# Four-layer trunk: window pooling, attention, gated convolution and feed-forward layers

A Trainium2 kernel in raw Bass, and a series of changes to it. Each change is traced through the code, then its result is given.

The kernel runs five instruction streams over one token block, ordered by hand-placed semaphores. The sync queue loads weight tiles into the four slots of `m.w_raw`; the scalar engine copies each tile to `m.w_hi` and raises `hi_ready`, the vector engine stores the remainder in `m.w_lo` and raises `lo_ready`, and the tensor engine raises `tile_used` after its matmuls. A slot is reloaded only after `free` has seen the `lo_ready` count of the tile that held it four tiles earlier. The hidden state `m.h` is updated by the vector engine, which counts its blocks in `h_ready`, and the scalar engine's squares for the norms are counted in `square_ready`. The relative-position table is expanded by gpsimd in `m.rel`, written to the DRAM tensor `rel_dram` and gathered with a skewed pitch into `m.bias`.

## The inputs

The reference program's inputs, by name, type and shape:

~~~text
x: float32 [1, 512, 1024]
meta_tokens: float32 [16, 1024]
norm_mix_g: float32 [4, 1024]
norm_ffn_g: float32 [4, 1024]
final_norm_g: float32 [1024]
rel_bias_table: float32 [32, 8]
pool_w: float32 [2, 4, 256, 256]
pool_b: float32 [2, 1024]
pool_scale: float32 [2, 1024]
attn_w_qkv: float32 [1, 1024, 3072]
attn_w_o: float32 [1, 1024, 1024]
attn_lambda_q1: float32 [1, 64]
attn_lambda_k1: float32 [1, 64]
attn_lambda_q2: float32 [1, 64]
attn_lambda_k2: float32 [1, 64]
attn_subln_g: float32 [1, 128]
conv_w_in: float32 [1, 1024, 2048]
conv_b_in: float32 [1, 2048]
conv_dw_w: float32 [1, 31, 1024]
conv_dw_b: float32 [1, 1024]
conv_ln_g: float32 [1, 1024]
conv_ln_b: float32 [1, 1024]
conv_w_out: float32 [1, 1024, 1024]
conv_b_out: float32 [1, 1024]
ffn_w_gate: float32 [4, 1024, 2816]
ffn_w_up: float32 [4, 1024, 2816]
ffn_w_down: float32 [4, 2816, 1024]
~~~

## The kernel

This version passes the check below. Parts that the changes do not touch are left out, as marked.

~~~python
import math
from contextlib import ExitStack
import numpy as np
import concourse.bass as bass
from concourse import mybir
F32 = mybir.dt.float32
F32R = mybir.dt.float32r
I32 = mybir.dt.int32
ALU = mybir.AluOpType
ACT = mybir.ActivationFunctionType
ds = bass.ds
P = 128
D = 1024
SEQ = 512
META = 16
TOK = META + SEQ
HALF = TOK // 2
NB = D // P
PAIRS = NB // 2
NF = 2816 // P
HEADS = 8
HEAD_DIM = 64
BUCKETS = 32
MAX_DIST = 128
CHUNK = 64
TAPS = 31
TENSOR_TAPS = 13
UPAD = TAPS - 1
WINDOWS = (2, 4, 8, 16)
PADW = META + TOK
QT = SEQ // P
RMS_EPS, LN_EPS, SUBLN_EPS = 1e-6, 1e-5, 1e-5
LAM_INIT = 0.8 - 0.6 * math.exp(-0.3 * 1)
SLOT = 1024
SLOTS = 4
DOWN_SPLIT = (6, 6, 5, 5)
MASKED = -1e30
LOWEST = -3e38
RSQRT_SEED = 0x5F3759DF
REL0 = -(TOK - 1)
REL_N = P - REL0
REL_PITCH = 656
# ... lines 43 to 45 left out
ROWS = 64
(R_POOL0, R_FFN0, R_ATTN, R_FFN1, R_CONV, R_LN, R_FFN2, R_POOL3, R_FFN3, R_FINAL) = range(10)
SUMS_OF_PAIRS = (R_POOL0, R_LN)
SUMS_OF_SQUARES = (R_FFN0, R_FFN3)
(H_IN, H_POOL0, H_FFN0, H_ATTN, H_FFN1, H_CONV, H_FFN2, H_POOL3, H_FFN3) = range(9)
(Y_POOL0, Y_FFN0, Y_ATTN, Y_FFN1, Y_CONV, Y_FFN2, Y_POOL3, Y_FFN3) = range(8)
POOL_ORDER = (3, 0, 1, 2)
def t5_bucket(rel):
    half, exact = BUCKETS // 2, BUCKETS // 4
    n = abs(rel)
    if n >= exact:
        ratio = np.log(np.float32(n) / np.float32(exact)) / np.float32(math.log(MAX_DIST / exact))
        n = min(exact + int(np.float32(ratio * np.float32(half - exact))), half - 1)
    return n + (half if rel > 0 else 0)
def bucket_runs():
    runs = []
# ... lines 62 to 68 left out
def plan():
    cols, first = [], {}
    def phase(name, sizes):
        first[name] = len(cols)
        cols.extend(sizes)
        assert len(cols) % SLOTS == 0
    for layer in range(4):
        if layer in (0, 3):
# ... lines 77 to 84 left out
        phase(f"down{layer}", [n * P for n in DOWN_SPLIT] * NB)
    return cols, first
class Placer:
    def __init__(self, nc, offset, end):
        self.nc, self.offset, self.end = nc, offset, end
# ... lines 90 to 94 left out
class Memory:
    def __init__(self, nc, ctx):
# ... lines 97 to 99 left out
        ctx.enter_context(nc.sbuf_tensor("arena", [P, words], F32))
# ... lines 101 to 130 left out
        self.table = new("table", [HEADS, BUCKETS])
        self.rel = new("rel", [HEADS, REL_PITCH])
        self.x_square = new("x_square", [P, NB * TOK])
        self.pool_z = new("pool_z", [P, 2, PADW])
        self.pool_s0 = new("pool_s0", [P, 2, PADW])
# ... lines 136 to 185 left out
        self.cv_sig = new("cv_sig", [P, TOK])
        self.cv_u = new("cv_u", [P, UPAD + TOK])
        self.cv_odd = new("cv_odd", [P, TOK])
        self.cv = new("cv", [P, NB * TOK])
        self.cv_sum = new("cv_sum", [P, TOK])
        self.cv_mean = new("cv_mean", [P, TOK])
        self.cv_square = new("cv_square", [P, NB * TOK])
        self.u_hi = new("u_hi", [P, 2, UPAD + TOK], F32R)
        self.u_lo = new("u_lo", [P, 2, UPAD + TOK], F32R)
        self.vec_hi = new("vec_hi", [P, NB * ROWS], F32R)
        self.vec_lo = new("vec_lo", [P, NB * ROWS], F32R)
        conv_at = new.offset
        self.cv_hi = new("cv_hi", [P, NB * TOK], F32R)
        self.cv_lo = new("cv_lo", [P, NB * TOK], F32R)
        new = Placer(nc, conv_at, new.offset)
        self.tap_hi = new("tap_hi", [P, 2, TENSOR_TAPS, P], F32R)
        self.tap_lo = new("tap_lo", [P, 2, TENSOR_TAPS, P], F32R)
        new = Placer(nc, y_at, end)
        self.out_rows = new("out_rows", [P, QT, D])
        self.gain_rows = new("gain_rows", [P, D])
class Semaphores:
    def __init__(self, sem):
        self.x_in = sem("x_in")
        self.vec_in = sem("vec_in")
        self.lam_in = sem("lam_in")
        self.table_in = sem("table_in")
        self.rel_out = sem("rel_out")
        self.bias_in = sem("bias_in")
        self.gain_in = sem("gain_in")
        self.out_done = sem("out_done")
        self.vec_zeroed = sem("vec_zeroed")
        self.vec_ready = sem("vec_ready")
        self.consts_ready = sem("consts_ready")
        self.rel_ready = sem("rel_ready")
        self.rows_turned = sem("rows_turned")
        self.lam_sums = sem("lam_sums")
        self.lam_exps = sem("lam_exps")
        self.hi_ready = sem("hi_ready")
        self.lo_ready = sem("lo_ready")
        self.tile_used = sem("tile_used")
        self.h_ready = sem("h_ready")
        self.sumsq_ready = sem("sumsq_ready")
        self.token_sums = sem("token_sums")
        self.diag_ready = sem("diag_ready")
        self.rstd_sums = sem("rstd_sums")
        self.rstd_ready = sem("rstd_ready")
        self.y_hi_ready = sem("y_hi_ready")
        self.y_ready = sem("y_ready")
        self.gate_ready = sem("gate_ready")
        self.pairs_read = sem("pairs_read")
        self.silu_ready = sem("silu_ready")
        self.hid_ready = sem("hid_ready")
        self.hid_hi_ready = sem("hid_hi_ready")
# ... lines 239 to 277 left out
        self.out_turned = sem("out_turned")
        self.out_ready = sem("out_ready")
def wait(eng, sem, value):
    if not (isinstance(value, int) and value <= 0):
        eng.wait_ge(sem, value)
def pool_sums(r):
    return sum(x not in SUMS_OF_PAIRS for x in range(r))
def squares_before(r):
    return NB * sum(x in SUMS_OF_PAIRS + SUMS_OF_SQUARES for x in range(r))
def turn_number(h, what):
    if isinstance(h, int) and h == 1:
        return {"v": 0, "w01": 1, "w2": 2}[what]
    if isinstance(h, int) and h == HEADS + 1:
        return 5 * h - 7 + {"w3": 0, "o": 1}[what]
    return h * 5 + ({"w3": 0, "v": 1, "o": 2, "w01": 3, "w2": 4}[what] - 7)
def wt_at(j):
    return P * (j * (j + 1) // 2)
def trunk(nc, a, out):
    cols, first = plan()
    tiles = len(cols)
    ctx = ExitStack()
    with ctx:
        m = Memory(nc, ctx)
        s = Semaphores(lambda name: ctx.enter_context(nc.semaphore(name)))
        raw_in = [ctx.enter_context(nc.semaphore(f"raw_in{i}")) for i in range(SLOTS)]
        ps = ctx.enter_context(nc.psum_tensor("ps", [P, 8, 512], F32))
        rel_dram = nc.dram_tensor("rel_scratch", [HEADS, P, REL_PITCH], F32, kind="Internal").ap()
        def vec_col(row, block):
            return m.vec[:, ds(block * ROWS + row, 1)]
        def blk(t, d, t0=0, n=TOK):
            return t[:, ds(d * TOK + t0, n)]
        def halves(ap, half=HALF):
            return ap if half == SEQ else ap.rearrange("p (b n) -> p b n", b=2)
        def banks(b, half):
            return ps[:, b, 0:SEQ] if half == SEQ else ps[:, b:b + 2, 0:half]
        block = ctx.enter_context(nc.Block())
        @block.sync
        def _(sp):
            for i in range(QT):
                sp.dma_start(m.x_rows[:, i, :], a["x"][0, i * P:(i + 1) * P, :]).then_inc(s.x_in, 16)
            sp.dma_start(m.meta_rows[:, :], a["meta_tokens"]).then_inc(s.x_in, 16)
            sp.wait_ge(s.vec_zeroed, 1)
            for row, name in ((ROW_MIX, "norm_mix_g"), (ROW_FFN, "norm_ffn_g"), (ROW_POOL_B, "pool_b"),
                              (ROW_POOL_S, "pool_scale"), (ROW_DWB, "conv_dw_b"), (ROW_LNG, "conv_ln_g"),
                              (ROW_LNB, "conv_ln_b"), (ROW_CONV_OUT, "conv_b_out")):
                n = a[name].shape[0]
                sp.dma_start(m.vec_rows[row:row + n, :], a[name]).then_inc(s.vec_in, 16)
            sp.dma_start(m.vec_rows[ROW_CONV_IN:ROW_CONV_IN + 2, :],
                         a["conv_b_in"].rearrange("o (r n) -> (o r) n", r=2)).then_inc(s.vec_in, 16)
            sp.dma_start(m.vec_rows[ROW_DW:ROW_DW + TAPS, :], a["conv_dw_w"][0]).then_inc(s.vec_in, 16)
            sp.dma_start(m.vec_rows[ROW_SUBLN:ROW_SUBLN + 1, 0:P], a["attn_subln_g"]).then_inc(s.vec_in, 16)
            def load(off, i, per, src, at_col, width):
                slot = off % SLOTS
                sp.dma_start(m.w_raw[:, slot, at_col:at_col + width].rearrange("p (k c) -> p k c", k=src.shape[1]),
                             src).then_inc(raw_in[slot], 16)
            def free(off, i, per):
                if off >= SLOTS:
                    sp.wait_ge(s.lo_ready, off + i * per - SLOTS + 1)
            def columns(w, rows0, n_rows, c):
                return w[rows0:rows0 + n_rows, ds(c, P)].rearrange("(k p) c -> p k c", p=P)
            def load_pool(name, j):
                for n, g in enumerate(POOL_ORDER):
                    free(first[name] + n, 0, 0)
                    load(first[name] + n, 0, 0, a["pool_w"][j, g].rearrange("(k p) c -> p k c", p=P), 0, 512)
            def load_pairs(name, w0, w1, n):
                t0 = first[name]
                with sp.Fori(0, n // 2) as i:
                    for c in range(4):
                        free(t0 + c, i, 4)
                        load(t0 + c, i, 4, columns((w0, w1)[c % 2], 0, D, i * (2 * P) + (c // 2) * P), 0, SLOT)
            def load_out(name, w, split, per_round):
                t0 = first[name]
                per = per_round * len(split)
                with sp.Fori(0, NB // per_round) as i:
                    for c in range(per):
                        k0, n = sum(split[:c % len(split)]), split[c % len(split)]
                        free(t0 + c, i, per)
                        load(t0 + c, i, per, columns(w, k0 * P, n * P, i * (per_round * P) + (c // len(split)) * P),
                             0, n * P)
            def load_ffn(layer):
                load_pairs(f"up{layer}", a["ffn_w_gate"][layer], a["ffn_w_up"][layer], NF)
                load_out(f"down{layer}", a["ffn_w_down"][layer], DOWN_SPLIT, 2)
            load_pool("pool0", 0)
            for n, name in enumerate(("attn_lambda_q1", "attn_lambda_k1", "attn_lambda_q2", "attn_lambda_k2")):
                sp.dma_start(m.lam_rows[:, n, :], a[name].to_broadcast([P, HEAD_DIM])).then_inc(s.lam_in, 16)
            with nc.allow_non_contiguous_dma(reason="256 values, once"):
                sp.dma_start(m.table[:, :], a["rel_bias_table"].rearrange("b h -> h b")).then_inc(s.table_in, 16)
            sp.wait_ge(s.rel_ready, 1)
            sp.dma_start(rel_dram, m.rel[:, :].rearrange("h (o n) -> h o n", o=1).to_broadcast([HEADS, P, REL_PITCH]))\
                .then_inc(s.rel_out, 16)
            sp.wait_ge(s.rel_out, 16)
            load_ffn(0)
            t0 = first["attn"]
            w = a["attn_w_qkv"][0]
            with sp.Fori(0, HEADS) as i:
                for c, (k0, n, c0) in enumerate(((0, 8, 0), (0, 8, D), (0, 4, 2 * D), (4, 4, 2 * D))):
                    free(t0 + c, i, 4)
                    load(t0 + c, i, 4, columns(w, k0 * P, n * P, i * P + c0), 0, n * P)
            load_out("attn_out", a["attn_w_o"][0], (8,), 4)
            load_ffn(1)
            w = a["conv_w_in"][0]
            load_pairs("conv_in", w[:, 0:D], w[:, D:2 * D], NB)
            load_out("conv_out", a["conv_w_out"][0], (8,), 4)
            load_ffn(2)
            load_pool("pool3", 1)
            load_ffn(3)
            sp.wait_ge(s.tile_used, tiles)
            sp.dma_start(m.gain_rows[:, :], a["final_norm_g"].rearrange("(o n) -> o n", o=1).to_broadcast([P, D]))\
                .then_inc(s.gain_in, 16)
            for i in range(QT):
                sp.wait_ge(s.out_ready, i + 1)
                sp.dma_start(out[0, i * P:(i + 1) * P, :], m.out_rows[:, i, :]).then_inc(s.out_done, 16)
            sp.wait_ge(s.out_done, 16 * QT)
        @block.gpsimd
        def _(pool):
            pool.memset(m.vec_rows[:, :], 0.0).then_inc(s.vec_zeroed, 1)
            pool.memset(m.ident[:, :], 0.0)
# ... lines 395 to 403 left out
            def sum_squares(r, hn):
# ... lines 405 to 408 left out
                with pool.Fori(0, NB) as d:
                    if r in SUMS_OF_SQUARES:
                        pool.wait_ge(s.square_ready, d + (squares_before(r) + 1))
                        square = blk(m.x_square, d)
                    else:
                        pool.wait_ge(s.h_ready, d + (NB * hn + 1))
                        pool.tensor_tensor(m.square[:, :], blk(m.h, d), blk(m.h, d), ALU.mult)
                        pool.drain()
# ... lines 417 to 431 left out
            pool.wait_ge(s.table_in, 16)
            pool.memset(m.rel[:, REL_N:], 0.0)
            for i0, n, b in bucket_runs():
                last = pool.tensor_copy(m.rel[:, i0:i0 + n], m.table[:, b:b + 1].to_broadcast([HEADS, n]))
            pool.drain().then_inc(s.rel_ready, 1)
            sum_windows(0)
            sum_squares(R_FFN0, H_POOL0)
            sum_squares(R_ATTN, H_FFN0)
            pool.wait_ge(s.tile_used, first["attn"])
            pool.wait_ge(s.rel_out, 16)
            pool.dma_start(m.bias[:, :].rearrange("p (h n) -> p h n", h=HEADS),
                           bass.AP(rel_dram.tensor, -REL0 - BIAS0, [[REL_PITCH - 1, P], [P * REL_PITCH, HEADS], [1, TOK]]))\
                .then_inc(s.bias_in, 16)
            pool.memset(m.weights_meta[:, :], 0.0)
# ... lines 446 to 452 left out
            def scale_rows(hd):
# ... lines 454 to 466 left out
                pool.tensor_tensor(m.o_rows[:, :, :], m.o_rows[:, :, :],
                                   r.rearrange("p (j o) -> p j o", o=1).to_broadcast([P, 5, P]), ALU.mult)\
                    .then_inc(s.o_scaled, 1)
            with pool.Fori(1, HEADS) as hd:
# ... lines 471 to 493 left out
        def _(pe):
# ... lines 495 to 501 left out
            def operand(t, k, t0, half):
                return lambda hf: t[:, k * TOK + t0 + hf * half:k * TOK + t0 + (hf + 1) * half]
# ... lines 504 to 522 left out
            def pool_layer(name, which, r, yn, hn):
                pe.wait_ge(s.h_ready, NB * hn)
                if r in SUMS_OF_PAIRS:
                    sum_squares(r, m.x_square)
                else:
                    sum_tokens(r)
                for n, g in enumerate(POOL_ORDER):
                    t = first[name] + n
                    pe.wait_ge(s.lo_ready, t + 1)
                    pe.wait_ge(s.y_ready, NB * yn + 2 * g + 2)
                    if n == 1:
                        pe.wait_ge(s.rstd_ready, r + 1)
                    if n >= 2:
                        pe.wait_ge(s.pool_read, 4 * which + n - 1)
                    for mo in range(2):
                        for k in range(2):
                            mm = chunk(4 * (n % 2) + 2 * mo, HALF, t % SLOTS, k * 2 * P + mo * P,
                                       operand(m.y_hi, 2 * g + k, 0, HALF), operand(m.y_lo, 2 * g + k, 0, HALF),
                                       k == 0, k == 1)
                    mm.then_inc(s.tile_used, 1)
                    if n == 0:
                        spread_rstd(r)
# ... lines 545 to 554 left out
            def pair_layer(name, n, e0, r, yn, hn, t0, half, conv=False):
# ... lines 556 to 568 left out
                def pairs(i, head, pars=range(2)):
                    for par in pars:
# ... lines 571 to 573 left out
                        elif head:
                            pe.wait_ge(s.h_ready, NB * hn + 7 + par)
                        else:
                            pe.wait_ge(s.pairs_read, i * 2 + (e0 + par - 1))
                        for c in range(2):
# ... lines 579 to 592 left out
                            if head and par == 0:
                                if c == 0:
                                    pe.wait_ge(s.h_ready, NB * (hn + 1))
                                    sum_tokens(r)
                                else:
# ... lines 598 to 609 left out
            def out_layer(name, hn, x_hi, x_lo, split, per_round, ready, ready0, entry, t0=0, half=HALF):
                tile0 = first[name]
                per = per_round * len(split)
                def round_of(i, head):
                    for g in range(per_round):
# ... lines 615 to 617 left out
                        else:
                            pe.wait_ge(s.h_ready, i * per_round + (NB * hn + g - 1))
                        k = 0
                        for c, n in enumerate(split):
# ... lines 622 to 633 left out
            def ffn(layer, r, yn, hn, t0=0, half=HALF):
                e0 = NF * layer + (NB if layer >= 2 else 0)
                pair_layer(f"up{layer}", NF, e0, r, yn, hn, t0, half)
                out_layer(f"down{layer}", hn + 1, m.hid_hi, m.hid_lo, DOWN_SPLIT, 2, s.hidden_ready, NF * layer,
                          [(s.pairs_read, e0 + NF - 1), (s.pairs_read, e0 + NF)], t0, half)
            def project(h, c, k0, k1):
                head = isinstance(h, int) and h == 0
                tile0 = first["attn"]
                if k0 == 0:
                    if head and c == 0:
                        pe.wait_ge(s.h_ready, NB * H_FFN0 + 7)
                    elif c == 2:
                        pe.wait_ge(s.qkv_read, h * 3 + 1)
# ... lines 647 to 698 left out
            def banks67_free(h, what):
                wait(pe, s.turned_lo, turn_number(h, what))
            def attn_out(g, k):
                tile = first["attn_out"] + g
                if k == 0:
# ... lines 704 to 710 left out
                    elif g >= 4:
                        pe.wait_ge(s.h_ready, NB * H_ATTN + g - 3)
                pe.wait_ge(s.turned_lo, turn_number(k + 2, "o") + 1)
                mm = chunk(2 * (g % 4), HALF, tile % SLOTS, k * P, operand(m.o_hi, k, 0, HALF),
# ... lines 715 to 717 left out
            def attention_step(h, proj, mid, old):
# ... lines 719 to 739 left out
                if proj:
                    project(h, 0, 4, 8)
                    if isinstance(h, int) and h == 0:
                        pe.wait_ge(s.h_ready, NB * (H_FFN0 + 1))
                        sum_tokens(R_ATTN)
                if old:
# ... lines 746 to 804 left out
            for d in range(NB):
                wait(pe, s.h_ready, d - 5)
                for i in range(QT):
                    mm = pe.transpose(ps[:, d % 6, i * P:(i + 1) * P], m.x_rows[:, i, d * P:(d + 1) * P],
# ... lines 809 to 842 left out
            ffn(3, R_FFN3, Y_FFN3, H_POOL3, META, SEQ)
            pe.wait_ge(s.h_ready, NB * (H_FFN3 + 1))
            for i in range(QT):
                if i == 3:
# ... lines 847 to 854 left out
        def ahead(name, n_groups, per_group, rounds):
            t0 = first[name]
            def tiles_of(last, g):
                shift = (rounds - 1) * (n_groups // rounds) * per_group if last else 0
                base = t0 + 2 + g * per_group
                return [(base + c, cols[base + c + shift] if base + c + shift < tiles else 0)
                        for c in range(per_group)]
            return tiles_of
        @block.scalar
        def _(act):
            def split_hi(t, i, per, n):
                if n == 0:
                    return
                slot = t % SLOTS
                act.wait_ge(raw_in[slot], (i * (per // SLOTS) + (t // SLOTS + 1)) * 16)
                if t >= SLOTS:
                    act.wait_ge(s.tile_used, i * per + (t - SLOTS + 1))
                act.activation(m.w_hi[:, slot, 0:n], m.w_raw[:, slot, 0:n], ACT.Copy).then_inc(s.hi_ready, 1)
            def y_hi(d, hn, yn, row, t0, n):
                act.wait_ge(s.h_ready, d + (NB * hn + 1))
                act.activation(blk(m.y_hi, d, t0, n), blk(m.h, d, t0, n), ACT.Copy, scale=vec_col(row, d))\
                   .then_inc(s.y_hi_ready, 1)
            def squares(ready, ready0, src, square):
                for d in range(NB):
                    act.wait_ge(ready, ready0 + d + 1)
                    act.activation(blk(square, d), blk(src, d), ACT.Square).then_inc(s.square_ready, 1)
            def rounds(name, groups, per_group, n_rounds, epilogue, peel=False):
                tiles_of = ahead(name, groups, per_group, n_rounds)
                per_round = groups // n_rounds
                def one(i, last):
                    for g in range(per_round):
                        for t, n in tiles_of(last, g):
                            split_hi(t, i, per_round * per_group, n)
                        epilogue(i * per_round + g)
                if peel:
                    one(0, False)
                with act.Fori(int(peel), n_rounds - 1) as i:
                    one(i, False)
                one(n_rounds - 1, True)
            def pool_layer(name, hn, yn, row):
                tile0 = first[name]
                for c in (2, 3):
                    split_hi(tile0 + c, 0, 0, cols[tile0 + c])
                if name == "pool0":
                    act.wait_ge(s.vec_ready, 1)
                    for d in range(NB):
                        y_hi(d, H_IN, Y_POOL0, ROW_MIX + 0, 0, TOK)
                for g in range(4):
                    for d in (2 * g, 2 * g + 1):
                        y_hi(d, hn, yn, row, 0, TOK)
                        act.activation(blk(m.x_square, d), blk(m.h, d), ACT.Square).then_inc(s.square_ready, 1)
                    if g < 2:
                        split_hi(tile0 + 4 + g, 0, 0, cols[tile0 + 4 + g])
            def ffn(layer, hn, yn, row, t0=0, n=TOK):
                f0 = NF * layer
                def pair(f):
                    act.wait_ge(s.gate_ready, f + (f0 + 1))
                    act.activation(m.silu[:, 0:n], m.gate[:, 0:n], ACT.Silu).then_inc(s.silu_ready, 1)
                    act.wait_ge(s.hid_ready, f + (f0 + 1))
                    act.activation(blk(m.hid_hi, f, t0, n), m.hid[:, 0:n], ACT.Copy).then_inc(s.hid_hi_ready, 1)
                rounds(f"up{layer}", NF, 2, NF // 2, pair)
                rounds(f"down{layer}", NB, 4, NB // 2,
                       lambda d: None if row is None else y_hi(d, hn, yn, row, 0, TOK))
            def exponentials(h, j):
                rows = P if j < QT else META
                keys = META + (j + 1) * P if j < QT else META
                act.wait_ge(s.scores_read, h * 5 + (j + 1))
                for c in range(2):
                    e = act.activation(m.scores[0:rows, c, 0:keys], m.scores[0:rows, c, 0:keys], ACT.Exp,
                                       bias=m.neg_max[0:rows, c:c + 1], accum_out=m.row_sum[0:rows, 5 * c + j:5 * c + j + 1])
                e.then_inc(s.exps_ready, 1)
            def weights_hi(h, what, j0, j1):
                act.wait_ge(s.turned, turn_number(h, what) + 1)
                at = slice(wt_at(j0), wt_at(j1 + 1))
                last = j1 + 1 + (j1 == 3)
                act.activation(m.wt_hi[:, at], ps[:, 7, 0:at.stop - at.start], ACT.Copy)
                act.activation(m.wtm_hi[:, j0:last, :],
                               ps[0:META, 6, 0:(last - j0) * P].rearrange("p (j e) -> p j e", e=P), ACT.Copy)\
                   .then_inc(s.turned_hi, 1)
            def attention_step(h, proj, mid, old):
                h1, h2 = h - 1, h - 2
                t0 = first["attn"]
                if mid:
                    wait(act, s.scores_done, h1 * 5)
                    for c, (hi, x) in enumerate(((m.q_hi, m.q), (m.k_hi, m.k))):
                        act.wait_ge(s.qkv_read, h1 * 3 + (c + 1))
                        act.activation(hi[:, :], x[:, :], ACT.Copy).then_inc(s.qk_hi_ready, 1)
                if old:
                    weights_hi(h, "w3", 3, 3)
                if proj:
                    split_hi(t0 + 2, h, 4, 512)
                if mid:
                    exponentials(h1, 0)
                if old:
                    act.wait_ge(s.pv_done, h2 + 1)
                    act.wait_ge(s.row_scales, h2 + 1)
                    for j in range(QT + 1):
                        e = act.activation(m.o_rows[:, j, :], ps[:, 4 + j // QT, (j % QT) * P:(j % QT + 1) * P],
                                           ACT.Copy, scale=m.row_scale[:, j:j + 1])
                    e.then_inc(s.o_copied, 1)
                    act.wait_ge(s.o_copied, h2 + 1)
                    for j in range(QT + 1):
                        e = act.activation(m.o_sq[:, j, :], m.o_rows[:, j, :], ACT.Square,
                                           accum_out=m.o_ss[:, j:j + 1])
                    e.then_inc(s.o_squares, 1)
                if mid:
                    act.wait_ge(s.turned, turn_number(h, "v") + 1)
                    act.activation(m.v_hi[:, 1:, :], ps[:, 7, :].rearrange("p (j e) -> p j e", j=QT), ACT.Copy)
                    act.activation(m.v_hi[0:META, 0, :], ps[0:META, 6, 0:P], ACT.Copy).then_inc(s.turned_hi, 1)
                if proj:
                    split_hi(t0 + 3, h, 4, 512)
                if mid:
                    exponentials(h1, 1)
                if proj:
                    split_hi(t0 + 4, h, 4, SLOT)
                if old:
                    act.wait_ge(s.turned, turn_number(h, "o") + 1)
                    act.activation(blk(m.o_hi, h2, META, SEQ), ps[:, 7, :], ACT.Copy, scale=m.sub_gain[:, 0:1])
                    act.activation(blk(m.o_hi, h2, 0, META), ps[:, 6, 0:META], ACT.Copy, scale=m.sub_gain[:, 0:1])\
                       .then_inc(s.turned_hi, 1)
                if mid:
                    exponentials(h1, 2)
                if mid:
                    weights_hi(h, "w01", 0, 1)
                if proj:
                    split_hi(t0 + 5, h, 4, SLOT)
                if mid:
                    exponentials(h1, 3)
                    exponentials(h1, 4)
                    weights_hi(h, "w2", 2, 2)
            for t in range(2):
                split_hi(t, 0, 0, cols[t])
            squares(s.h_ready, 0, m.h, m.x_square)
            pool_layer("pool0", H_POOL0, Y_FFN0, ROW_FFN + 0)
            act.wait_ge(s.lam_sums, 1)
            act.activation(m.lam_s[:, 2:4], m.lam_s[:, 0:2], ACT.Exp).then_inc(s.lam_exps, 1)
            ffn(0, H_FFN0, Y_ATTN, ROW_MIX + 1)
            attention_step(0, True, False, False)
            attention_step(1, True, True, False)
            with act.Fori(2, HEADS) as h:
                attention_step(h, True, True, True)
            attention_step(HEADS, False, True, True)
            attention_step(HEADS + 1, False, False, True)
            rounds("attn_out", NB, 1, 2, lambda d: y_hi(d, H_ATTN, Y_FFN1, ROW_FFN + 1, 0, TOK))
            ffn(1, H_FFN1, Y_CONV, ROW_MIX + 2)
            def conv_gate(c):
                act.wait_ge(s.pairs_read, c + (2 * NF + 1))
                act.activation(m.cv_sig[:, :], m.cv_gate[:, :], ACT.Sigmoid, bias=vec_col(ROW_CONV_IN + 1, c))\
                   .then_inc(s.sig_ready, 1)
                par = conv_parity[0] % 2
                conv_parity[0] += 1
                act.wait_ge(s.u_ready, c + 1)
                wait(act, s.conv_done, c - 1)
                act.activation(m.u_hi[:, par, :], m.cv_u[:, :], ACT.Copy).then_inc(s.u_hi_ready, 1)
                for tap in range(TENSOR_TAPS):
                    for dst, w in ((m.tap_hi, m.vec_hi), (m.tap_lo, m.vec_lo)):
                        e = act.activation(dst[:, par, tap, :], m.ident[:, :], ACT.Copy,
                                           scale=w[:, ds(c * ROWS + (ROW_DW + tap), 1)].bitcast(F32))
                e.then_inc(s.taps_ready, 1)
            conv_parity = [0]
            act.wait_ge(s.tile_used, first["conv_in"])
            act.activation(m.vec_hi[:, :], m.vec[:, :], ACT.Copy).then_inc(s.vec_hi_ready, 1)
            act.wait_ge(s.vec_lo_ready, 1)
            rounds("conv_in", NB, 2, NB // 2, conv_gate, True)
            squares(s.cv_centred, 0, m.cv, m.cv_square)
            for c in range(NB):
                act.wait_ge(s.cv_scaled, c + 1)
# ... lines 1022 to 1030 left out
        def _(dve):
            def split_lo(t, i, per, n):
                if n == 0:
                    return
                slot = t % SLOTS
                dve.wait_ge(s.hi_ready, i * per + (t + 1))
                dve.tensor_tensor(m.w_lo[:, slot, 0:n], m.w_raw[:, slot, 0:n],
                                  m.w_hi[:, slot, 0:n].bitcast(F32), ALU.subtract).then_inc(s.lo_ready, 1)
# ... lines 1039 to 1057 left out
            def add_squares(r, j, square):
                dve.wait_ge(s.square_ready, squares_before(r) + 2 * j + 2)
                a, b = blk(square, 2 * j), blk(square, 2 * j + 1)
                dve.tensor_tensor(a, a, b, ALU.add).then_inc(s.square_pairs, 1)
# ... lines 1062 to 1083 left out
            def rounds(name, groups, per_group, n_rounds, epilogue, before=None):
                tiles_of = ahead(name, groups, per_group, n_rounds)
                per_round = groups // n_rounds
                def one(i, last, head=False):
                    for g in range(per_round):
                        for t, n in tiles_of(last, g):
                            split_lo(t, i, per_round * per_group, n)
                        if head and g == 0 and before:
                            before()
                        epilogue(i * per_round + g)
# ... lines 1094 to 1100 left out
            def pool_layer(name, which, r, yn, row):
                tile0 = first[name]
                def read_product(n, z):
                    dve.wait_ge(s.tile_used, tile0 + n + 1)
                    for b in range(2):
                        e = dve.scalar_tensor_tensor(out=halves(z[:, b, META:]), in0=banks(4 * (n % 2) + 2 * b, HALF),
                                                     scalar=vec_col(ROW_POOL_S + which, 2 * POOL_ORDER[n] + b),
                                                     in1=halves(m.rstd[:, :]), op0=ALU.mult, op1=ALU.mult)
                    e.then_inc(s.pool_read, 1)
                def sum_windows(g):
                    src = m.pool_z
                    for level in range(g + 1):
                        dst = (m.pool_s0, m.pool_s1)[level % 2]
                        back = 1 << level
                        dve.drain()
                        dve.tensor_tensor(dst[:, :, META:], src[:, :, META:], src[:, :, META - back:PADW - back],
                                          ALU.add)
                        src = dst
                    return src
                def residual(g, z, sums):
                    win = WINDOWS[g]
                    short = slice(META, META + win - 1)
                    dve.drain()
                    dve.scalar_tensor_tensor(out=m.pooled[:, :, win - 1:], in0=sums[:, :, META + win - 1:],
                                             scalar=1.0 / win, in1=z[:, :, META + win - 1:],
                                             op0=ALU.mult, op1=ALU.subtract)
                    for b in range(2):
                        dve.tensor_tensor(sums[:, b, short], sums[:, b, short], m.inv_count[:, 0:win - 1], ALU.mult)
                    dve.drain()
                    dve.tensor_tensor(m.pooled[:, :, 0:win - 1], sums[:, :, short], z[:, :, short], ALU.subtract)
                    dve.drain()
                    for b in range(2):
                        d = 2 * g + b
                        dve.scalar_tensor_tensor(out=blk(m.h, d), in0=m.pooled[:, b, :],
                                                 scalar=m.pool_bs[:, which, d:d + 1], in1=blk(m.h, d),
                                                 op0=ALU.add, op1=ALU.add).then_inc(s.h_ready, 1)
                for c in (2, 3):
                    split_lo(tile0 + c, 0, 0, cols[tile0 + c])
                if name == "pool0":
                    for d in range(NB):
                        y_lo(d, Y_POOL0, ROW_MIX + 0, 0, TOK)
                rstd_of(r, RMS_EPS)
                read_product(0, m.wide_z)
                for n in range(1, 4):
                    g = POOL_ORDER[n]
                    read_product(n, m.pool_z)
                    sums = sum_windows(g)
                    if g > 0:
                        for d in (2 * g - 2, 2 * g - 1):
                            y_lo(d, yn, row, 0, TOK)
                        split_lo(tile0 + 3 + g, 0, 0, cols[tile0 + 3 + g])
                    residual(g, m.pool_z, sums)
                dve.wait_ge(s.wide_summed, which + 1)
                residual(3, m.wide_z, m.wide_s1)
                for d in range(NB - 4, NB):
                    y_lo(d, yn, row, 0, TOK)
            def out_rounds(name, per_group, n_rounds, half, t0, bank_bias, yn, row, sets=(0, 4)):
                def add(d):
# ... lines 1159 to 1165 left out
                    else:
                        e = dve.scalar_tensor_tensor(out=hd, in0=banks(base, half), scalar=vec_col(bank_bias, d),
                                                     in1=hd, op0=ALU.add, op1=ALU.add)
                    e.then_inc(s.h_ready, 1)
                    if row is not None:
                        y_lo(d, yn, row, 0, TOK)
# ... lines 1172 to 1235 left out
            def weights_lo(h, what, j0, j1):
                dve.wait_ge(s.turned_hi, turn_number(h, what) + 1)
                at = slice(wt_at(j0), wt_at(j1 + 1))
                last = j1 + 1 + (j1 == 3)
                dve.tensor_tensor(m.wt_lo[:, at], ps[:, 7, 0:at.stop - at.start], m.wt_hi[:, at].bitcast(F32),
                                  ALU.subtract)
                dve.tensor_tensor(m.wtm_lo[:, j0:last, :],
                                  ps[0:META, 6, 0:(last - j0) * P].rearrange("p (j e) -> p j e", e=P),
                                  m.wtm_hi[:, j0:last, :].bitcast(F32), ALU.subtract).then_inc(s.turned_lo, 1)
# ... lines 1245 to 1249 left out
            def attention_step(h, proj, mid, old):
# ... lines 1251 to 1261 left out
                if proj:
                    split_lo(t0 + 2, h, 4, 512)
                if mid:
                    combine(h1, 0)
# ... lines 1266 to 1285 left out
                if proj:
                    split_lo(t0 + 3, h, 4, 512)
                if mid:
                    combine(h1, 1)
                    row_maxima(h1, 2)
                if old:
                    dve.wait_ge(s.turned_hi, turn_number(h, "o") + 1)
                    dve.scalar_tensor_tensor(out=blk(m.o_lo, h2, META, SEQ), in0=ps[:, 7, :],
                                             scalar=m.sub_gain[:, 0:1], in1=blk(m.o_hi, h2, META, SEQ).bitcast(F32),
                                             op0=ALU.mult, op1=ALU.subtract)
                    dve.scalar_tensor_tensor(out=blk(m.o_lo, h2, 0, META), in0=ps[:, 6, 0:META],
                                             scalar=m.sub_gain[:, 0:1], in1=blk(m.o_hi, h2, 0, META).bitcast(F32),
                                             op0=ALU.mult, op1=ALU.subtract).then_inc(s.turned_lo, 1)
                if proj:
                    split_lo(t0 + 4, h, 4, SLOT)
                    read_projection(h, 1, m.k, 1.0)
                if mid:
                    weights_lo(h, "w01", 0, 1)
                    combine(h1, 2)
                    row_maxima(h1, 3)
                if proj:
                    split_lo(t0 + 5, h, 4, SLOT)
                if mid:
                    combine(h1, 3)
                if proj:
                    read_projection(h, 2, m.v, 1.0)
                if mid:
                    row_maxima(h1, 4)
                    combine(h1, 4)
                    weights_lo(h, "w2", 2, 2)
            for t in range(2):
                split_lo(t, 0, 0, cols[t])
            dve.wait_ge(s.rows_turned, 1)
            dve.tensor_copy(m.h[:, :].rearrange("p (d n) -> p d n", d=NB)[:, :, 0:META],
                            ps[:, 6, 0:NB * META].rearrange("p (d n) -> p d n", d=NB))
            for d in range(NB):
                dve.wait_ge(s.rows_turned, d + 2)
                dve.tensor_copy(blk(m.h, d, META, SEQ), ps[:, d % 6, :]).then_inc(s.h_ready, 1)
                if d >= 3 and d % 2 == 1:
                    add_squares(R_POOL0, d // 2 - 1, m.x_square)
            add_squares(R_POOL0, PAIRS - 1, m.x_square)
            dve.wait_ge(s.rows_turned, NB + 2)
            dve.tensor_copy(m.vec[:, :], ps[:, 7, :]).then_inc(s.vec_ready, 1)
            dve.drain()
            by_block = m.vec[:, :].rearrange("p (d r) -> p r d", d=NB)
            dve.tensor_tensor(m.pool_bs[:, :, :], by_block[:, ROW_POOL_B:ROW_POOL_B + 2, :],
                              by_block[:, ROW_POOL_S:ROW_POOL_S + 2, :], ALU.mult)
            dve.wait_ge(s.lam_in, 16 * 4)
            for n in range(2):
                dve.drain()
                e = dve.tensor_tensor_reduce(out=m.lam_prod[:, :], in0=m.lam_rows[:, 2 * n, :],
                                             in1=m.lam_rows[:, 2 * n + 1, :], scale=1.0, scalar=0.0, op0=ALU.mult,
                                             op1=ALU.add, accum_out=m.lam_s[:, n:n + 1])
            e.then_inc(s.lam_sums, 1)
            dve.tensor_scalar(m.sub_gain[:, :], vec_col(ROW_SUBLN, 0), 1.0 - LAM_INIT, None, ALU.mult)
            pool_layer("pool0", 0, R_POOL0, Y_FFN0, ROW_FFN + 0)
            dve.wait_ge(s.lam_exps, 1)
            dve.scalar_tensor_tensor(out=m.neg_lam[:, :], in0=m.lam_s[:, 3:4], scalar=-LAM_INIT,
                                     in1=m.lam_s[:, 2:3], op0=ALU.add, op1=ALU.subtract)
            ffn(0, R_FFN0, Y_ATTN, ROW_MIX + 1)
            attention_step(0, True, False, False)
            attention_step(1, True, True, False)
            with dve.Fori(2, HEADS) as h:
                attention_step(h, True, True, True)
            attention_step(HEADS, False, True, True)
            attention_step(HEADS + 1, False, False, True)
            out_rounds("attn_out", 1, 2, HALF, 0, None, Y_FFN1, ROW_FFN + 1, (0, 2, 4, 6))
            ffn(1, R_FFN1, Y_CONV, ROW_MIX + 2)
# ... lines 1354 to 1395 left out
            def conv_start():
                dve.memset(m.cv_u[:, 0:UPAD], 0.0)
                rstd_of(R_CONV, RMS_EPS)
# ... lines 1399 to 1430 left out
INPUTS = """x meta_tokens norm_mix_g norm_ffn_g final_norm_g rel_bias_table pool_w pool_b pool_scale
# ... lines 1432 to 1434 left out
def kernel(**inputs):
# ... lines 1436 to 1439 left out
    for name in INPUTS:
        arrays[f"in_{name}"] = np.ascontiguousarray(inputs[name])
        a[name] = nc.dram_tensor(f"in_{name}", arrays[f"in_{name}"].shape, F32, kind="ExternalInput").ap()
    out = nc.dram_tensor("out_rows_dram", (1, SEQ, D), F32, kind="ExternalOutput").ap()
# ... lines 1444 to 1447 left out
~~~

## The check

Each version is built for the chip and then run in the instruction-level simulator with its race detector on. The run must end, and the outputs must be finite and agree with the reference within bounds. A version can fail by a data race (a PSUM bank conflict among them), a semaphore race, a deadlock, NaN or inf, wrong values, a read of memory that it has not written, or a refusal by the build. The simulator fills memory that was never written with NaN and refuses most reads of bytes that still belong to an earlier tile.

## Change 1, to the kernel above

~~~diff
--- before.py
+++ after.py
@@ -209,6 +209,7 @@
         self.vec_in = sem("vec_in")
         self.lam_in = sem("lam_in")
         self.table_in = sem("table_in")
+        self.rel_once_out = sem("rel_once_out")
         self.rel_out = sem("rel_out")
         self.bias_in = sem("bias_in")
         self.gain_in = sem("gain_in")
@@ -301,6 +302,7 @@
         s = Semaphores(lambda name: ctx.enter_context(nc.semaphore(name)))
         raw_in = [ctx.enter_context(nc.semaphore(f"raw_in{i}")) for i in range(SLOTS)]
         ps = ctx.enter_context(nc.psum_tensor("ps", [P, 8, 512], F32))
+        rel_once = nc.dram_tensor("rel_once", [HEADS, REL_PITCH], F32, kind="Internal").ap()
         rel_dram = nc.dram_tensor("rel_scratch", [HEADS, P, REL_PITCH], F32, kind="Internal").ap()
         def vec_col(row, block):
             return m.vec[:, ds(block * ROWS + row, 1)]
@@ -362,10 +364,6 @@
                 sp.dma_start(m.lam_rows[:, n, :], a[name].to_broadcast([P, HEAD_DIM])).then_inc(s.lam_in, 16)
             with nc.allow_non_contiguous_dma(reason="256 values, once"):
                 sp.dma_start(m.table[:, :], a["rel_bias_table"].rearrange("b h -> h b")).then_inc(s.table_in, 16)
-            sp.wait_ge(s.rel_ready, 1)
-            sp.dma_start(rel_dram, m.rel[:, :].rearrange("h (o n) -> h o n", o=1).to_broadcast([HEADS, P, REL_PITCH]))\
-                .then_inc(s.rel_out, 16)
-            sp.wait_ge(s.rel_out, 16)
             load_ffn(0)
             t0 = first["attn"]
             w = a["attn_w_qkv"][0]
@@ -899,6 +897,8 @@
                     act.wait_ge(s.vec_ready, 1)
                     for d in range(NB):
                         y_hi(d, H_IN, Y_POOL0, ROW_MIX + 0, 0, TOK)
+                    act.wait_ge(s.rel_ready, 1)
+                    act.dma_start(rel_once, m.rel[:, :]).then_inc(s.rel_once_out, 16)
                 for g in range(4):
                     for d in (2 * g, 2 * g + 1):
                         y_hi(d, hn, yn, row, 0, TOK)
@@ -982,12 +982,15 @@
                     exponentials(h1, 3)
                     exponentials(h1, 4)
                     weights_hi(h, "w2", 2, 2)
+            squares(s.h_ready, 0, m.h, m.x_square)
             for t in range(2):
                 split_hi(t, 0, 0, cols[t])
-            squares(s.h_ready, 0, m.h, m.x_square)
             pool_layer("pool0", H_POOL0, Y_FFN0, ROW_FFN + 0)
             act.wait_ge(s.lam_sums, 1)
             act.activation(m.lam_s[:, 2:4], m.lam_s[:, 0:2], ACT.Exp).then_inc(s.lam_exps, 1)
+            act.wait_ge(s.rel_once_out, 16)
+            act.dma_start(rel_dram, rel_once.rearrange("h (o n) -> h o n", o=1).to_broadcast([HEADS, P, REL_PITCH]))\
+                .then_inc(s.rel_out, 16)
             ffn(0, H_FFN0, Y_ATTN, ROW_MIX + 1)
             attention_step(0, True, False, False)
             attention_step(1, True, True, False)
@@ -1313,8 +1316,6 @@
                     row_maxima(h1, 4)
                     combine(h1, 4)
                     weights_lo(h, "w2", 2, 2)
-            for t in range(2):
-                split_lo(t, 0, 0, cols[t])
             dve.wait_ge(s.rows_turned, 1)
             dve.tensor_copy(m.h[:, :].rearrange("p (d n) -> p d n", d=NB)[:, :, 0:META],
                             ps[:, 6, 0:NB * META].rearrange("p (d n) -> p d n", d=NB))
@@ -1324,6 +1325,8 @@
                 if d >= 3 and d % 2 == 1:
                     add_squares(R_POOL0, d // 2 - 1, m.x_square)
             add_squares(R_POOL0, PAIRS - 1, m.x_square)
+            for t in range(2):
+                split_lo(t, 0, 0, cols[t])
             dve.wait_ge(s.rows_turned, NB + 2)
             dve.tensor_copy(m.vec[:, :], ps[:, 7, :]).then_inc(s.vec_ready, 1)
             dve.drain()
~~~

The relative-bias write moves from the sync queue to the scalar queue and goes in two steps through a new DRAM tensor, `rel_once`, while the scalar and vector engines split the first two weight tiles after the squares. Two things are to be checked: whether `hi_ready`, `h_ready` and `square_ready` admit no circular wait in the new orders, and whether `rel_dram` is complete before `m.bias` is gathered.

`squares(s.h_ready, 0, m.h, m.x_square)` now opens the scalar stream and waits for `h_ready` 1 to 8. The vector engine raises those after waits on `rows_turned`. At d = 3, 5 and 7 its `add_squares` asks `square_ready` for 2, 4 and 6, when `h_ready` stands at 4, 6 and 8; the last call asks for 8 against 8. The transposes ask `h_ready` for at most 2. `split_hi` of tiles 0 and 1 follows, needing only `raw_in` at 16 from loads that pass `free` without a wait, and `split_lo` then finds `hi_ready` at 1 and 2. Each wait looks back to work already released, so no circle closes. The scalar engine's new wait on `rel_ready` rests on `table_in`, whose DMA the sync queue issues after no wait but that on `vec_zeroed`.

One DMA raises `rel_once_out` by 16, and `act.wait_ge(s.rel_once_out, 16)` precedes the DMA into `rel_dram`. That DMA is now the only one raising `rel_out`, and gpsimd waits for 16 before its gather. The Trainium skill's page "DMA: Bandwidth & Descriptors" says the full 16 means all data has landed. The scalar engine goes on to `ffn(0, ...)` without waiting on `rel_out`, so gpsimd's `tile_used` wait is also fed.

Verdict: it passes the check.

Result: the version passed the check.

## Change 2, on top of change 1

~~~diff
--- before.py
+++ after.py
@@ -897,8 +897,6 @@
                     act.wait_ge(s.vec_ready, 1)
                     for d in range(NB):
                         y_hi(d, H_IN, Y_POOL0, ROW_MIX + 0, 0, TOK)
-                    act.wait_ge(s.rel_ready, 1)
-                    act.dma_start(rel_once, m.rel[:, :]).then_inc(s.rel_once_out, 16)
                 for g in range(4):
                     for d in (2 * g, 2 * g + 1):
                         y_hi(d, hn, yn, row, 0, TOK)
@@ -985,6 +983,8 @@
             squares(s.h_ready, 0, m.h, m.x_square)
             for t in range(2):
                 split_hi(t, 0, 0, cols[t])
+            act.wait_ge(s.rel_ready, 1)
+            act.dma_start(rel_once, m.rel[:, :]).then_inc(s.rel_once_out, 16)
             pool_layer("pool0", H_POOL0, Y_FFN0, ROW_FFN + 0)
             act.wait_ge(s.lam_sums, 1)
             act.activation(m.lam_s[:, 2:4], m.lam_s[:, 0:2], ACT.Exp).then_inc(s.lam_exps, 1)
~~~

The scalar engine's wait on `rel_ready` and its DMA of `m.rel` into `rel_once` move from inside `pool_layer`, after the first `y_hi` loop, to just before the `pool_layer` call. Two things are to be checked: whether the gpsimd engine reaches its `rel_ready` increment without needing scalar work that now follows the wait, and whether `rel_once` has fully landed before the DMA into `rel_dram` reads it.

Ahead of `pool.drain().then_inc(s.rel_ready, 1)` gpsimd waits for `table_in` at 16. The sync queue issues that table DMA after its wait on `vec_zeroed`, raised by gpsimd's first memset, and after `load_pool("pool0", 0)`, whose tiles 0 to 3 skip the wait in `free` because `off >= SLOTS` is false. Now behind the scalar engine's wait are `split_hi` of tiles 2 and 3 and the `y_hi` loops. They can hold up the vector engine at `hi_ready` 3, but neither `vec_zeroed` nor `table_in` depends on them, and gpsimd's `sum_windows(0)` comes after the increment. The wait on `rel_ready` is therefore met.

The increment sits on a drain, which the Trainium skill's page "PSUM — Partial Sum Buffer" describes as waiting until the engine is fully idle, so `m.rel` is complete when the DMA reads it. That DMA alone adds 16 to `rel_once_out`. `act.wait_ge(s.rel_once_out, 16)` still stands after `pool_layer`, directly before the DMA from `rel_once` into `rel_dram`; 16 is the full count of the single write, so `rel_once` has landed before it is read.

Verdict: it passes the check.

Result: the version passed the check.

## Change 3, on top of change 1

~~~diff
--- before.py
+++ after.py
@@ -364,6 +364,10 @@
                 sp.dma_start(m.lam_rows[:, n, :], a[name].to_broadcast([P, HEAD_DIM])).then_inc(s.lam_in, 16)
             with nc.allow_non_contiguous_dma(reason="256 values, once"):
                 sp.dma_start(m.table[:, :], a["rel_bias_table"].rearrange("b h -> h b")).then_inc(s.table_in, 16)
+            sp.wait_ge(s.rel_ready, 1)
+            sp.dma_start(rel_dram, m.rel[:, :].rearrange("h (o n) -> h o n", o=1).to_broadcast([HEADS, P, REL_PITCH]))\
+                .then_inc(s.rel_out, 16)
+            sp.wait_ge(s.rel_out, 16)
             load_ffn(0)
             t0 = first["attn"]
             w = a["attn_w_qkv"][0]
~~~

The sync queue again writes `rel_dram` directly from `m.rel` and waits on `rel_out`, while the scalar queue keeps its own two-step write of the same tensor. Two things are to be checked: whether `rel_out` at 16 means that every write of `rel_dram` has landed before the gather into `m.bias`, and whether the two DMAs into `rel_dram` are ordered against each other.

`rel_out` now receives 16 from the sync queue's DMA and 16 from the scalar queue's, 32 in all, while gpsimd still has `pool.wait_ge(s.rel_out, 16)` before the gather. The sync queue's write alone satisfies that count, so 16 does not show that both writes have landed.

The two writes themselves are ordered. The sync queue waits for `rel_out` at 16 before `load_ffn(0)`, whose first load takes slot 0 and brings `raw_in[0]` to 32. The scalar engine's `split_hi` of tile 4 inside `pool_layer` waits for that 32, and its DMA into `rel_dram` comes after `pool_layer`.

The scalar write thus begins when `rel_out` is already 16, and nothing waits for 32. Gpsimd's `tile_used` wait follows scalar work issued after that DMA, but issue is not completion: the Trainium skill's page "DMA: Bandwidth & Descriptors" leaves only the completion semaphore to order transfers. The gather's read of `rel_dram` races with the scalar queue's write. Both writes carry the same values from `m.rel`, so the second write changes no value; the race detector's rule is what is broken.

Verdict: it fails with a data race.

Result: the version failed with a data race.

~~~text
RaceCondition: Single-core race (core 0)
READ(rel_scratch) without proper synchronization with prior op WRITE(rel_scratch) that updates rel_out to 32, but this READ only waited on rel_out >= 16. Both are SDMA packets (numbered per (queue, engine) ring, over the whole run, in the order their producers registered them): prior is packets on HWDGE queue of Activation (qActDynamicHW) engines 0,1,2,3,4,5,6,7 (#1 on engine 0); current is packets on SWDGE queue 0 (qPoolDynamic) engines 0,1,2,3,4,5,6,7,8,9,10,11,12,13,14,15 (#0 on engine 0): different DMA queues, and nothing but a waited semaphore orders packets across queues. Remedy: wait th [cut]
[cut]
~~~
